# A change to a kernel

A Trainium2 kernel in raw Bass. Each change is traced through the code before it is run; then its result is given, and at the end why.

## The inputs

From the reference program:

~~~python
D_MODEL = 1024
BATCH = 1
SEQ = 1024
DEPTH = 1
DEC_BATCH = 8
DEC_SEQ = 8
PAST_LEN = 8192
PAGE_SIZE = 128
D_MIX = D_MODEL
RG_WIDTH = D_MIX // 2
RG_HEADS = 8
RG_HEAD_DIM = RG_WIDTH // RG_HEADS
CONV_WIDTH = 4
RG_C = 8.0
GLA_WIDTH = D_MIX - RG_WIDTH
GLA_HEADS = 4
GLA_DV = GLA_WIDTH // GLA_HEADS
GLA_DK = GLA_DV // 2
GLA_KEY_WIDTH = GLA_HEADS * GLA_DK
GLA_GATE_RANK = 16
GLA_GATE_NORMALIZER = 16.0
GLA_CHUNK = 32
D_FF = 2816
N_MEM = 256
XA_HEADS = 4
XA_HEAD_DIM = D_MODEL // XA_HEADS
EPS = 1e-6
OFF_RG_X = 0
OFF_RG_Y = OFF_RG_X + RG_WIDTH
OFF_Q = OFF_RG_Y + RG_WIDTH
OFF_K = OFF_Q + GLA_KEY_WIDTH
OFF_V = OFF_K + GLA_KEY_WIDTH
OFF_G = OFF_V + GLA_WIDTH
OFF_A = OFF_G + GLA_WIDTH
D_IN = OFF_A + GLA_GATE_RANK
kernel_name = "hymba_rglru_gla_macaron_memxattn_step"
~~~

The reference program's inputs, by name, type and shape:

~~~text
x_prompt: float32 [1, 1024, 1024]
x_sample: float32 [8, 8, 1024]
cache_mem_k: float32 [8, 256, 4, 256]
cache_mem_v: float32 [8, 256, 4, 256]
state_conv: float32 [8, 3, 512]
state_rglru: float32 [8, 512]
state_gla: float32 [8, 4, 64, 128]
mem_prompt: float32 [1, 256, 1024]
ffn1_norm: float32 [1024]
ffn1_w_gate: float32 [1024, 2816]
ffn1_w_up: float32 [1024, 2816]
ffn1_w_down: float32 [2816, 1024]
mix_norm: float32 [1024]
w_in: float32 [1024, 2576]
conv_w: float32 [4, 512]
conv_b: float32 [512]
rg_w_a: float32 [8, 64, 64]
rg_b_a: float32 [8, 64]
rg_w_x: float32 [8, 64, 64]
rg_b_x: float32 [8, 64]
rg_lambda: float32 [512]
rg_out_norm: float32 [512]
gla_w_a2: float32 [16, 256]
gla_b_a2: float32 [256]
gla_out_norm: float32 [128]
w_out: float32 [1024, 1024]
xattn_norm: float32 [1024]
mem_norm: float32 [1024]
w_cq: float32 [1024, 1024]
w_ck: float32 [1024, 1024]
w_cv: float32 [1024, 1024]
w_co: float32 [1024, 1024]
ffn2_norm: float32 [1024]
ffn2_w_gate: float32 [1024, 2816]
ffn2_w_up: float32 [1024, 2816]
ffn2_w_down: float32 [2816, 1024]
final_norm: float32 [1024]
~~~

## The kernel

This version passes the check below. Parts that the changes do not touch are left out, as marked.

~~~python
from contextlib import ExitStack
import concourse.bass as bass
from concourse import mybir
P = 128
D = 1024
KT = D // P
FF = 2816
FT = FF // P
SEQ, NSEQ, TS = 1024, 8, 8
SAMPLE = NSEQ * TS
TOK = SEQ + SAMPLE
MEM = 256
HEADS = 4
RANK = 16
CH = 32
# ... lines 16 to 18 left out
NMAX = 384
NPROMPT = [384, 384, 256]
TT = NMAX // P
# ... lines 22 to 29 left out
V_BA, V_BX, V_LAM, V_BA2 = 73, 77, 81, 85
NV = 87
C_ONES, C_ID, C_ROW, C_M32, C_M8, C_SCAN, C_SCAN2 = 0, 128, 256, 264, 392, 456, 840
NC_A = 256
NCONST = 1160
# ... lines 35 to 50 left out
        self.kind, self.n, self.groups, self.rows, self.N, self.outs = kind, n, groups, rows, N, outs
# ... lines 52 to 66 left out
    before = list(NORMS.values())
# ... lines 68 to 77 left out
TURN = {}
# ... lines 79 to 162 left out
def program(nc, a, out):
# ... lines 164 to 166 left out
    with ctx:
        def at(name, shape, offset, dtype=F32):
            offset = (offset + 31) // 32 * 32
            size = 4
            for s in shape[1:]:
                size *= s
            assert offset + size <= end, (name, offset + size - end)
            return nc.alloc_sbuf_tensor_at(name, shape, dtype, offset=offset), offset + size
# ... lines 175 to 179 left out
        vec, o = at("vec", [P, NV + 1], o)
        rgc, o = at("rgc", [P, 8, 4], o)
# ... lines 182 to 188 left out
        yb, _ = at("yb", [P, KT, TOK], operands)
# ... lines 190 to 194 left out
        frow, _ = at("frow", [P, 4, TOK], o)
# ... lines 196 to 204 left out
        S, _ = at("S", [P, 8, 2, P], hole_hi)
        qm, q = at("qm", [P, 2, KT, SAMPLE], hole_hi)
        pt0, _ = at("pt0", [P, 2 * HEADS, P], q)
        cmix, q = at("cmix", [P, NCONST - NC_A], hole_lo)
        pt1, _ = at("pt1", [P, 2 * HEADS, P], q)
# ... lines 210 to 214 left out
        pr, _ = at("pr", [P, 2, HEADS, MEM], hole_raw)
# ... lines 216 to 218 left out
        xn_lo, o2 = at("xn_lo", [P, KT, NMAX], o, F32R)
        o = o2
        mo_hi, o2 = at("mo_hi", [P, KT, NMAX], o, F32R)
        B, q = at("B", [P, 2, NMAX], o)
        s0_b, _ = at("s0_b", [P, 2, 2, P], q)
        I, _ = at("I", [P, 4, NMAX], o + 4 * 4 * NMAX)
        o = o2
        mo_lo, o2 = at("mo_lo", [P, KT, NMAX], o, F32R)
        s0_a, _ = at("s0_a", [P, NSEQ - 2, 2, P], o)
        Z, q = at("Z", [P, 2, NMAX], o)
        E_, _ = at("E_", [P, 2, NMAX], q)
        T_, _ = at("T_", [P, 4, NMAX], o + 4 * 4 * NMAX)
        osb, _ = at("osb", [P, 4, NMAX], o + 4 * 4 * NMAX)
        qa, _ = at("qa", [P, KT, NMAX], o)
        o = o2
        region = o
        xbuf, o = at("xbuf", [P, 4, 3 + NMAX], o)
        xs, o = at("xs", [P, 4, NSEQ, 3 + TS], o)
        ybuf, o = at("ybuf", [P, 4, NMAX], o)
        kmem, o2 = at("kmem", [P, KT, MEM], region)
        memx, _ = at("memx", [P, KT, MEM], o2)
        vmem, o2 = at("vmem", [P, 2, D], o2)
        o = max(o, o2)
        union = o
        gg, o = at("gg", [P, 4, NMAX], o)
        vt, o = at("vt", [P, TT, 4 * P], o)
# ... lines 245 to 247 left out
        hcar, o = at("hcar", [P, 4, 1], o)
        h0, o = at("h0", [P, 4, NSEQ], o)
        h0a, o = at("h0a", [P, 4, NSEQ], o)
        hlast, o = at("hlast", [P, 4, 1 + NSEQ], o)
        temps = o
# ... lines 253 to 261 stand in the diff
        mx, o = at("mx", [P, 2, 4, HEADS], o)
        ps = ctx.enter_context(nc.psum_tensor("ps", [P, 8, 512], F32))
        ones, ident = cst[:, C_ONES:C_ONES + P], cst[:, C_ID:C_ID + P]
        def mixc(c0, n):
            return cmix[:, c0 - NC_A:c0 - NC_A + n]
        def sem(name):
# ... lines 268 to 281 left out
        lam_done, wal_done = sem("lam_done"), sem("wal_done")
# ... lines 283 to 286 left out
        kdm_done, max_done, pr_done, ohi_done, qm_done, ss_done, sv_done = [
            sem(k) for k in ("kdm_done", "max_done", "pr_done", "ohi_done", "qm_done", "ss_done", "sv_done")]
# ... lines 289 to 291 left out
        def bank(*key):
            return ps[:, TURN[key][0], :]
        def fill_wait(eng, *key):
            b, used, _ = TURN[key]
            if used:
                eng.wait_ge(bank_free[b], used)
        def full_wait(eng, *key):
            b, _, filled = TURN[key]
# ... lines 300 to 304 left out
        def read_wait(eng, *key):
            b, used, _ = TURN[key]
            eng.wait_ge(bank_free[b], used + 1)
        def tokens(n):
            return slice(OFFS[n], OFFS[n] + NS[n])
        def s0(b):
            return s0_a[:, b] if b < NSEQ - 2 else s0_b[:, b - NSEQ + 2]
        def norm_source(kind, n, q):
# ... lines 313 to 317 left out
            return (memx if kind == "mem" else x)[:, 4 * q:4 * q + 4, slice(0, N) if kind == "mem" else tokens(n)]
        GATE_UP_STEPS = 6 * ITS
        DOWNS = 3 * KT * ITS
        def wait_source(eng, kind, n):
# ... lines 322 to 327 left out
            elif kind == "glo":
                for t in range(TT):
                    for e in range(2):
                        read_wait(eng, "o", n, t, e)
# ... lines 332 to 342 left out
        def _(sp):
# ... lines 344 to 346 left out
            sp.dma_start(cst[:, :], a["consts"][:, 0:NC_A]).then_inc(const_in, 16)
            sp.dma_start(vec[:, 0:NV], a["vectors"]).then_inc(const_in, 16)
# ... lines 349 to 376 left out
            for t in range(MIX_TILES):
                if t == 4:
                    sp.wait_ge(down_done, DOWNS)
                    sp.dma_start(cmix[:, :], a["consts"][:, NC_A:NCONST]).then_inc(mix_in, 16)
# ... lines 381 to 386 left out
                if t == FIRST["memk", 0] + 3:
# ... lines 388 to 390 left out
                    for j in range(4):
                        sp.dma_start(out["conv_s"][:, j, :, :], xs[:, j, :, TS:TS + 3]).then_inc(stored, 16)
# ... lines 393 to 402 left out
                if t == FIRST["memk", 0] + 7:
                    for b in range(NSEQ):
                        read_wait(sp, "kvs", b)
                    read_wait(sp, "kv", 2, 1, 3)
                    sp.dma_start(out["s_s"][:, 0:NSEQ - 2], s0_a[:, :, :, :]).then_inc(states_stored, 16)
                    sp.dma_start(out["s_s"][:, NSEQ - 2:NSEQ], s0_b[:, :, :, :]).then_inc(states_stored, 16)
                    sp.dma_start(out["s_p"], S[:, (SEQ // CH) % 8, :, :]).then_inc(states_stored, 16)
# ... lines 410 to 419 left out
            for n in range(3):
                p = NORMS["fin", n]
                for h in range(2):
                    if h == 0:
                        sp.wait_ge(normed, p.out0 + 1)
                    else:
                        read_wait(sp, "rb", "fin", n, 0)
# ... lines 427 to 430 left out
        def _(pool):
# ... lines 432 to 445 left out
        def _(act):
            chain = [0]
            def link(ins):
                chain[0] += 1
                ins.then_inc(act_chain, 1)
                act.wait_ge(act_chain, chain[0])
            def prep(slot_, uses):
                act.wait_ge(raw_in[slot_], 16 * uses)
                nc.scalar.activation(w_hi_sb[:, slot_, :], raw[:, slot_, :], ACT.Copy).then_inc(w_hi, 1)
# ... lines 455 to 474 left out
            def norm_root(kind, n):
                p = NORMS[kind, n]
                read_wait(act, "st", kind, n)
# ... lines 478 to 482 left out
            def ffn(f):
                kinds = (("ffn1", "mix"), ("ffn2", "fin"))[f]
                def step(q0, s, first):
                    _, n = ffn_step(first, s)
# ... lines 487 to 531 left out
                        if f == 0:
                            for t in range(3):
                                mix_prep(t)
                        norm(kinds[1], 0)
                body(0, True, False)
                with act.Fori(1, ITS - 1) as it:
# ... lines 538 to 549 stand in the diff
                    act.wait_ge(mix_in, 16 * 5)
                    nc.scalar.activation(w_al_hi[:, :, :], R[:, 0, 0:KT * RANK].rearrange("p (k r) -> p k r", k=KT), ACT.Copy)\
                      .then_inc(wal_done, 1)
            def rg_act(n, j):
                N = NS[n]
                if j in (4, 5):
                    if j == 4:
                        act.wait_ge(wal_done, 2)
                    for i in range(4):
                        full_wait(act, "gate", n, 4 * (j - 4) + i)
                        dst, bias = ((R, V_BA), (I, V_BX))[j - 4]
                        ins = nc.scalar.activation(dst[:, i, 0:N], bank("gate", n, 4 * (j - 4) + i)[:, 0:N], ACT.Sigmoid,
                                                   bias=vec[:, bias + i:bias + i + 1])
                        release(ins, "gate", n, 4 * (j - 4) + i)
                if j == 6:
                    act.wait_ge(lam_done, 4)
                    for i in range(8):
                        read_wait(act, "gate", n, i)
                    for i in range(4):
                        nc.scalar.activation(T_[:, i, 0:N], R[:, i, 0:N], ACT.Tanh, scale=rgc[:, 5, i:i + 1])
                if j == 7:
                    for i in range(4):
                        ins = nc.scalar.activation(R[:, i, 0:N], R[:, i, 0:N], ACT.Exp, scale=rgc[:, 6, i:i + 1])
# ... lines 573 to 578 left out
            def gla_act(n):
                N = NS[n]
                read_wait(act, "z", n, 0)
                read_wait(act, "z", n, 1)
                link(nc.scalar.activation(E_[:, :, 0:N], Z[:, :, 0:N], ACT.Abs))
                link(nc.scalar.activation(E_[:, :, 0:N], E_[:, :, 0:N], ACT.Exp, scale=-1.0))
                nc.scalar.activation(E_[:, :, 0:N], E_[:, :, 0:N], ACT.Ln, bias=1.0).then_inc(soft_done, 1)
            def gla_exp(n):
                N = NS[n]
                act.wait_ge(b_out, n + 1)
                nc.scalar.activation(E_[:, :, 0:N], B[:, :, 0:N], ACT.Exp, scale=-1.0 / 16).then_inc(eneg_done, 1)
                act.wait_ge(db_out, n + 1)
                nc.scalar.activation(Z[:, :, 0:N], Z[:, :, 0:N], ACT.Exp, scale=1.0 / 16)
                nc.scalar.activation(B[:, :, 0:N], B[:, :, 0:N], ACT.Exp, scale=1.0 / 16).then_inc(edb_done, 1)
            def gla_gate(n):
                N = NS[n]
                act.wait_ge(evicted, FIRST["gla", n] + 12)
                nc.scalar.activation(gg[:, :, 0:N], gg[:, :, 0:N], ACT.Silu).then_inc(silug_done, 1)
# ... lines 597 to 603 stand in the diff
                for e in range(2):
                    full_wait(act, "o", n, t, e)
                    ins = nc.scalar.activation(osb[:, e:4:2, t * P:t * P + w],
                                               bank("o", n, t, e)[:, 0:2 * P].rearrange("p (a i) -> p a i", a=2)[:, :, 0:w], ACT.Copy)
                    release(ins, "o", n, t, e)
            for n in range(3):
# ... lines 610 to 675 left out
            def softmax(n, t):
# ... lines 677 to 679 left out
                if i >= 2:
                    full_wait(act, "pt", (i - 2) // TT, (i - 2) % TT, 1)
# ... lines 682 to 693 left out
            def out_hi(n, t):
                w = P if NPROMPT[n] > t * P else SAMPLE
                if w == P:
                    for q in range(2):
                        full_wait(act, "pv", n, t, q)
                        nc.scalar.activation(mo_hi[:, 4 * q:4 * q + 4, t * P:t * P + P],
                                             bank("pv", n, t, q)[:, :].rearrange("p (a i) -> p a i", a=4), ACT.Copy).then_inc(ohi_done, 1)
# ... lines 701 to 735 left out
        def _(dve):
            chain = [0]
            def link(ins):
                chain[0] += 1
                ins.then_inc(dve_chain, 1)
                dve.wait_ge(dve_chain, chain[0])
# ... lines 742 to 750 left out
            def norm_diag(kind, n, g):
# ... lines 752 to 755 left out
                nc.vector.tensor_tensor(diag[:, d % 2, 0:p.T, :], ident.rearrange("p (a i) -> p a i", a=1).to_broadcast([P, p.T, P]),
                                        st[:, 2, g * p.T:(g + 1) * p.T].rearrange("p (a i) -> p a i", i=1).to_broadcast([P, p.T, P]),
                                        ALU.mult).then_inc(diag_done, 1)
            def norm_sum(kind, n, q):
# ... lines 760 to 762 left out
                nc.vector.tensor_tensor(sq[:, 0, 0:p.N], sq[:, 0, 0:p.N], sq[:, 1, 0:p.N], ALU.add).then_inc(summed, 1)
# ... lines 764 to 770 left out
            def norm_rows(kind, n, between=None):
# ... lines 772 to 775 left out
                for half in range(p.groups * p.rows // 4):
                    for r in range(4):
# ... lines 778 to 788 left out
                        if row % p.rows == p.rows - 1:
                            release(ins, "rb", kind, n, g)
                            read_wait(dve, "rb", kind, n, g)
# ... lines 792 to 803 left out
                    rows = slice(4 * half, 4 * half + 4)
# ... lines 805 to 837 left out
            def ffn(f):
                G, X, Q = f * GATE_UP_STEPS, f * DOWNS, 3 * KT
                kinds = (("ffn1", "mix"), ("ffn2", "fin"))[f]
                def body(it, first, last=False):
                    q0 = 6 * it
                    for s in range(6):
# ... lines 844 to 860 left out
                        nc.vector.tensor_tensor(hf[:, s % 2, 0:N], sil[:, s % 2, 0:N], ps[:, b + 1, 0:N], ALU.mult).then_inc(h_done, 1)
# ... lines 862 to 868 left out
                    for n in range(3):
                        def add(m):
# ... lines 871 to 874 left out
                            nc.vector.scalar_tensor_tensor(out=x[:, m, tokens(n)], in0=ps[:, m % 4, 0:NS[n]], scalar=0.5,
                                                           in1=x[:, m, tokens(n)], op0=ALU.mult, op1=ALU.add).then_inc(x_added, 1)
                        if last and n == 1:
                            norm_sum(kinds[1], 0, 0)
                        if last and n == 2:
                            norm_head(kinds[1], 0, (1,))
                            for m in range(4):
                                add(m)
                            if f:
                                norm_sum("fin", 1, 0)
                            norm_wait_free(kinds[1], 0)
                            norm_rows(kinds[1], 0, lambda: [add(m) for m in range(4, KT)])
                        else:
                            for m in range(KT):
                                add(m)
                body(0, True)
# ... lines 891 to 910 stand in the diff
                N = NS[n]
                dve.wait_ge(tile_done, t + 1)
                src = ps[:, t % RING, 0:N]
                if kind == "rg":
                    if j < 4:
                        np_ = NPROMPT[n]
                        if n == 2:
                            nc.vector.tensor_copy(xs[:, j, :, 3:3 + TS], ps[:, t % RING, np_:N].rearrange("p (b t) -> p b t", t=TS))
# ... lines 919 to 928 left out
                else:
                    ins = nc.vector.tensor_tensor(x[:, j, tokens(n)], x[:, j, tokens(n)], src, ALU.add)
                ins.then_inc(evicted, 1)
            def evict_values(n):
                t = FIRST["gla", n]
                dve.wait_ge(tile_done, t + 4)
                for i in range(TT):
                    w = min(P, NS[n] - i * P)
                    if w < P:
                        nc.vector.memset(vt[w:P, i, :], 0.0)
                    ins = nc.vector.tensor_copy(vt[0:w, i, :], ps[0:w, i, :])
                ins.then_inc(evicted, 4)
            def rg_conv(n):
# ... lines 942 to 945 left out
                for tap in range(4):
                    for j in range(4):
                        w = vec[:, V_CW + 4 * tap + j:V_CW + 4 * tap + j + 1]
                        parts = [(xc[:, j, 0:np_], xbuf[:, j, tap:tap + np_])]
                        if n == 2:
                            parts.append((xc[:, j, np_:N].rearrange("p (b t) -> p b t", t=TS), xs[:, j, :, tap:tap + TS]))
                        for dst, src in parts:
                            if tap == 0:
                                ins = nc.vector.tensor_scalar(dst, src, w, vec[:, V_CB + j:V_CB + j + 1], ALU.mult, ALU.add)
                            else:
                                ins = nc.vector.scalar_tensor_tensor(out=dst, in0=src, scalar=w, in1=dst, op0=ALU.mult, op1=ALU.add)
                    if tap < 3:
                        link(ins)
                ins.then_inc(conv_done, 1)
                if n < 2:
                    dve.wait_ge(conv_done, n + 1)
                    link(nc.vector.tensor_copy(xbuf[:, :, 0:3], xbuf[:, :, np_:np_ + 3]))
            def rg_vec(n, j):
                N, np_ = NS[n], NPROMPT[n]
                if j == 7:
                    dve.wait_ge(decay_done, n + 1)
                    link(nc.vector.tensor_tensor(I[:, :, 0:N], I[:, :, 0:N], xc[:, :, 0:N], ALU.mult))
                    link(nc.vector.tensor_tensor(xc[:, :, 0:N], R[:, :, 0:N], R[:, :, 0:N], ALU.mult))
                    nc.vector.scalar_tensor_tensor(out=T_[:, :, 0:N], in0=xc[:, :, 0:N], scalar=1.0, in1=T_[:, :, 0:N],
                                                   op0=ALU.add, op1=ALU.mult).then_inc(mult_ready, 1)
                if j == 9:
                    dve.wait_ge(root_mult, n + 1)
                    link(nc.vector.tensor_tensor(I[:, :, 0:N], I[:, :, 0:N], T_[:, :, 0:N], ALU.mult))
                    if n == 2:
                        starts_a = R[:, :, np_:N].rearrange("p j (b t) -> p j b t", t=TS)[:, :, :, 0]
                        starts_u = I[:, :, np_:N].rearrange("p j (b t) -> p j b t", t=TS)[:, :, :, 0]
                        link(nc.vector.tensor_tensor(h0a[:, :, :], starts_a, h0[:, :, :], ALU.mult))
                        link(nc.vector.tensor_tensor(starts_u, starts_u, h0a[:, :, :], ALU.add))
                        link(nc.vector.memset(starts_a, 0.0))
# ... lines 980 to 985 left out
                    else:
                        nc.vector.tensor_copy(hlast[:, :, 0:1], xc[:, :, np_ - 1:np_])
                        nc.vector.tensor_copy(hlast[:, :, 1:], xc[:, :, np_ + TS - 1:N:TS])
                if j == 10:
                    dve.wait_ge(y_done, n + 1)
                    nc.vector.tensor_tensor(I[:, :, 0:N], xc[:, :, 0:N], ybuf[:, :, 0:N], ALU.mult).then_inc(rg_out, 1)
            def low_rank(n):
                N = NS[n]
                full_wait(dve, "low", n)
                ins = nc.vector.tensor_copy(al[:, 0:N], bank("low", n)[0:RANK, 0:N])
                release(ins, "low", n)
            def z_vec(n):
                N = NS[n]
                for j in range(2):
                    full_wait(dve, "z", n, j)
                    ins = nc.vector.tensor_scalar(Z[:, j, 0:N], bank("z", n, j)[:, 0:N], vec[:, V_BA2 + j:V_BA2 + j + 1], None, ALU.add)
# ... lines 1002 to 1004 left out
            def gla_cumsum(n):
                N, np_ = NS[n], NPROMPT[n]
                dve.wait_ge(soft_done, n + 1)
                link(nc.vector.scalar_tensor_tensor(out=Z[:, :, 0:N], in0=Z[:, :, 0:N], scalar=0.0, in1=E_[:, :, 0:N],
                                                    op0=ALU.min, op1=ALU.subtract))
                mask = mixc(C_SCAN2, N) if n == 2 else mixc(C_SCAN, N)
                for j in range(2):
                    ins = nc.vector.tensor_tensor_scan(B[:, j, 0:N], mask, Z[:, j, 0:N], 0.0, ALU.mult, ALU.add)
                ins.then_inc(b_out, 1)
                dve.wait_ge(b_out, n + 1)
                for lo, hi, c in [(0, np_, CH)] + ([(np_, N, TS)] if n == 2 else []):
# ... lines 1016 to 1020 left out
            def gla_scaled(n):
# ... lines 1022 to 1025 left out
                link(nc.vector.tensor_tensor(kd[:, :, 0:N], qk[:, 2:4, 0:N], Z[:, :, 0:N], ALU.mult))
                nc.vector.tensor_tensor(qk[:, 2:4, 0:N], qk[:, 2:4, 0:N], E_[:, :, 0:N], ALU.mult)
                nc.vector.scalar_tensor_tensor(out=qk[:, 0:2, 0:N], in0=qk[:, 0:2, 0:N], scalar=0.125, in1=B[:, :, 0:N],
                                               op0=ALU.mult, op1=ALU.mult).then_inc(qk_out, 1)
            def gla_scores(n, t):
                i = TT * n + t
                prompt = NPROMPT[n] > t * P
                w = P if prompt else SAMPLE
                mask = (mixc(C_M32, P) if prompt else mixc(C_M8, SAMPLE))[0:w, :].rearrange("p (a i) -> p a i", a=1).to_broadcast([w, 2, w])
                for e in range(2):
                    full_wait(dve, "at", n, t, e)
                    if i >= 2:
                        full_wait(dve, "o", (i - 2) // TT, (i - 2) % TT, e)
                    if w < P:
                        nc.vector.memset(AT[w:P, i % 2, 2 * e:2 * e + 2, 0:w], 0.0)
                    ins = nc.vector.tensor_tensor(AT[0:w, i % 2, 2 * e:2 * e + 2, 0:w],
                                                  bank("at", n, t, e)[0:w, 0:2 * w].rearrange("p (a i) -> p a i", a=2), mask, ALU.mult)
                    release(ins, "at", n, t, e)
            def gla_states(n, t, lo=0, hi=P // CH):
                tile = TT * n + t
                for c in range(lo, hi):
                    g = 4 * tile + c
                    full_wait(dve, "kv", n, t, c)
                    if g + 1 >= 8:
                        old = (g + 1 - 8) // 4
                        full_wait(dve, "o", old // TT, old % TT, 1)
                    for p in range(2):
                        for e in range(2):
                            rows = slice(64 * e, 64 * e + 64)
                            col = t * P + (c + 1) * CH - 1
                            ins = nc.vector.scalar_tensor_tensor(
                                out=S[rows, (g + 1) % 8, p, :], in0=S[rows, g % 8, p, :], scalar=B[rows, p, col:col + 1],
# ... lines 1058 to 1068 stand in the diff
                    for p in range(2):
                        for e in range(2):
                            rows = slice(64 * e, 64 * e + 64)
                            col = NPROMPT[2] + TS * b + TS - 1
                            ins = nc.vector.scalar_tensor_tensor(
                                out=s0(b)[rows, p, :], in0=s0(b)[rows, p, :], scalar=B[rows, p, col:col + 1],
                                in1=bank("kvs", b)[rows, (2 * p + e) * P:(2 * p + e + 1) * P], op0=ALU.mult, op1=ALU.add)
                    release(ins, "kvs", b)
            def gla_tile(n, t):
                gla_scores(n, t)
                if NPROMPT[n] > t * P:
                    gla_states(n, t)
            dve.wait_ge(down_done, DOWNS)
            nc.vector.memset(S[:, 0, :, :], 0.0)
            link(nc.vector.memset(xbuf[:, :, 0:3], 0.0))
            for j in range(8):
                evict("rg", 0, j)
            dve.wait_ge(wal_done, 1)
# ... lines 1087 to 1092 stand in the diff
                z_vec(n)
                for j in range(4, 12):
                    evict("gla", n, j)
                    if n < 2 and j in (5, 10):
                        norm_sum("mix", n + 1, j // 10)
                    if j == 6:
# ... lines 1099 to 1122 left out
                    norm_rows("glo", n)
                    evict("rg", n + 1, 6)
                    evict("rg", n + 1, 7)
                    rg_conv(n + 1)
                else:
                    norm_sum("mem", 0, 0)
# ... lines 1129 to 1135 stand in the diff
                    evict("memk", 0, 0)
                    evict("memk", 0, 1)
                    gla_sample_states(0, 4)
                    evict("memk", 0, 2)
                    gla_sample_states(4, NSEQ)
                    evict("memk", 0, 3)
# ... lines 1142 to 1159 left out
            def row_max(n, t):
                w = P if NPROMPT[n] > t * P else SAMPLE
                i = TT * n + t
                for q in range(2):
                    full_wait(dve, "sc", n, t, q)
                    ins = nc.vector.tensor_reduce(mx[0:w, i % 2, 0, 2 * q:2 * q + 2],
                                                  bank("sc", n, t, q)[0:w, :].rearrange("p (a m) -> p a m", a=2), AX.X, ALU.max)
                link(ins)
                nc.vector.tensor_scalar(mx[0:w, i % 2, 1, :], mx[0:w, i % 2, 0, :], -1.0 / 16, None, ALU.mult).then_inc(max_done, 1)
            def normalise(n, t):
                w = P if NPROMPT[n] > t * P else SAMPLE
                i = TT * n + t
                for q in range(2):
                    read_wait(dve, "sc", n, t, q)
                link(nc.vector.reciprocal(mx[0:w, i % 2, 3, :], mx[0:w, i % 2, 2, :]))
                for h in range(HEADS):
                    ins = nc.vector.tensor_scalar(pr[0:w, i % 2, h, :], pr[0:w, i % 2, h, :], mx[0:w, i % 2, 3, h:h + 1], None, ALU.mult)
                ins.then_inc(pr_done, 1)
            def out_lo(n, t):
                w = P if NPROMPT[n] > t * P else SAMPLE
                m = 4 if w == P else 8
                for q in range(2 if w == P else 1):
                    key = ("pv", n, t, q) if w == P else ("ot", 2)
                    dve.wait_ge(ohi_done, 2 * (TT * n + t) + q + 1)
                    ins = nc.vector.tensor_tensor(mo_lo[:, 4 * q:4 * q + m, t * P:t * P + w],
                                                  bank(*key)[:, 0:m * w].rearrange("p (a i) -> p a i", a=m),
                                                  mo_hi[:, 4 * q:4 * q + m, t * P:t * P + w].bitcast(F32), ALU.subtract)
                    release(ins, *key)
            def sample_probs():
                for q in range(2):
                    read_wait(dve, "pt", 2, 2, q)
                link(nc.vector.memset(qm[:, :, :, :], 0.0))
                for b in range(NSEQ):
                    if b >= 2:
                        dve.wait_ge(sv_done, b - 1)
                        link(nc.vector.memset(qm[:, b % 2, :, TS * (b - 2):TS * (b - 1)], 0.0))
                    c = slice(TS * b, TS * b + TS)
                    nc.vector.tensor_copy(qm[:, b % 2, :, c], pt[(3 * TT - 1) % 2][:, :, c]).then_inc(qm_done, 1)
            def sample_queries(lo, hi):
                if lo == 0:
                    dve.wait_ge(evicted, FIRST["cq", 2] + 8)
                    link(nc.vector.memset(qm[:, :, :, :], 0.0))
                for b in range(lo, hi):
                    if b >= 2:
                        dve.wait_ge(ss_done, b - 1)
                        link(nc.vector.memset(qm[:, b % 2, :, TS * (b - 2):TS * (b - 1)], 0.0))
                    c = NPROMPT[2] + TS * b
                    nc.vector.tensor_copy(qm[:, b % 2, :, TS * b:TS * b + TS], qa[:, :, c:c + TS]).then_inc(qm_done, 1)
# ... lines 1208 to 1245 left out
        def _(pe):
# ... lines 1247 to 1282 left out
            def ffn(f):
# ... lines 1284 to 1335 left out
            def tile(t, k4, hi, lo, N, norm_of=None):
# ... lines 1337 to 1339 left out
                for k in range(KT):
                    if norm_of and k in (0, 4):
                        pe.wait_ge(normed, NORMS[norm_of].out0 + k // 4 + 1)
                    c = slice(k * P, k * P + P)
# ... lines 1344 to 1354 left out
            def token_tiles(first, hi, lo, N):
                pe.wait_ge(evicted, first)
                for k4 in range(4):
                    pe.wait_ge(w_lo, FFN_TILES + first + k4 + 1)
                    for kk in range(2):
                        k = 2 * k4 + kk
                        c = slice(kk * 512, kk * 512 + 512)
                        for i in range((N + P - 1) // P):
                            r = slice(i * P, min(N, i * P + P))
# ... lines 1364 to 1368 left out
            def gates(n):
                N = NS[n]
                pe.wait_ge(conv_done, n + 1)
                for j in range(8):
                    fill_wait(pe, "gate", n, j)
                    filled(nc.tensor.matmul(bank("gate", n, j)[:, 0:N], bd[:, j, :], xc[:, j % 4, 0:N], start=True, stop=True), "gate", n, j)
            def low_rank(n):
# ... lines 1376 to 1379 left out
                for k in range(KT):
                    ins = split_mm(bank("low", n)[0:RANK, 0:N], w_al_hi[:, k, :], w_al_lo[:, k, :], xn_hi[:, k, 0:N], xn_lo[:, k, 0:N],
                                   k == 0, k == KT - 1)
                filled(ins, "low", n)
            def decay_logits(n):
                N = NS[n]
                read_wait(pe, "low", n)
                for j in range(2):
                    fill_wait(pe, "z", n, j)
                    filled(nc.tensor.matmul(bank("z", n, j)[:, 0:N], w_a2[:, j * P:j * P + P], al[:, 0:N], start=True, stop=True), "z", n, j)
            def gla_a(n, t):
                prompt = NPROMPT[n] > t * P
                w = P if prompt else SAMPLE
                cols = slice(t * P, t * P + w)
                if t == 0:
                    pe.wait_ge(qk_out, n + 1)
                fill_wait(pe, "kdt", n, t)
                for p in range(2):
                    ins = nc.tensor.transpose(bank("kdt", n, t)[0:w, p * P:p * P + P], kd[:, p, cols], ident)
                filled(ins, "kdt", n, t)
                for e in range(2):
                    rows = slice(64 * e, 64 * e + 64)
                    fill_wait(pe, "at", n, t, e)
                    for p in range(2):
                        ins = nc.tensor.matmul(bank("at", n, t, e)[0:w, p * w:p * w + w], qk[rows, 2 + p, cols], qk[rows, p, cols],
                                               start=True, stop=True)
                    filled(ins, "at", n, t, e)
# ... lines 1407 to 1417 stand in the diff
                w = P if prompt else SAMPLE
                tile = TT * n + t
                for e in range(2):
                    rows = slice(64 * e, 64 * e + 64)
                    fill_wait(pe, "o", n, t, e)
                    read_wait(pe, "at", n, t, e)
                    if prompt:
                        read_wait(pe, "kv", n, t, 2)
                    else:
                        pe.wait_ge(s0_in, 32)
                    dst = bank("o", n, t, e)
                    for p in range(2):
                        h = 2 * p + e
                        nc.tensor.matmul(dst[:, p * P:p * P + w], vt[:, t, h * P:h * P + P], AT[:, tile % 2, 2 * e + p, 0:w],
                                         start=True, stop=False)
                        if prompt:
                            for c in range(P // CH):
                                s = slice(t * P + c * CH, t * P + (c + 1) * CH)
                                ins = nc.tensor.matmul(dst[:, p * P + c * CH:p * P + (c + 1) * CH], S[rows, (4 * tile + c) % 8, p, :],
                                                       qk[rows, p, s], start=False, stop=(c == P // CH - 1))
                        else:
                            for b in range(NSEQ):
                                s = slice(t * P + TS * b, t * P + TS * b + TS)
                                ins = nc.tensor.matmul(dst[:, p * P + TS * b:p * P + TS * b + TS], s0(b)[rows, p, :],
# ... lines 1442 to 1453 stand in the diff
            ffn(0)
            pe.wait_ge(x_added, DOWNS)
            tiles(FIRST["rg", 0], 2, xn_hi, xn_lo, NS[0], ("mix", 0))
            for n in range(3):
                low_rank(n)
                token_tiles(FIRST["gla", n], xn_hi, xn_lo, NS[n])
# ... lines 1460 to 1564 left out
            def attend(n, t):
                prompt = NPROMPT[n] > t * P
                i = TT * n + t
                for q in range(2):
                    read_wait(pe, "pt", n, t, q)
# ... lines 1570 to 1598 left out
            def sample_transpose():
                for q in range(2):
                    read_wait(pe, "pv", 2, 2, q)
                fill_wait(pe, "ot", 2)
                for f in range(KT):
                    ins = nc.tensor.transpose(bank("ot", 2)[:, f * SAMPLE:(f + 1) * SAMPLE],
                                              pr[0:SAMPLE, (3 * TT - 1) % 2, f // 2, (f % 2) * P:(f % 2 + 1) * P], ident[0:SAMPLE, 0:SAMPLE])
                filled(ins, "ot", 2)
            for n in range(3):
# ... lines 1608 to 1624 left out
                for t in range(TT):
                    for q in range(2):
                        if t:
                            read_wait(pe, "sc", n, t, q)
                        if NPROMPT[n] > t * P:
                            read_wait(pe, "pv", n, t, q)
                        elif q == 0:
                            read_wait(pe, "ot", 2)
# ... lines 1633 to 1637 left out
            ffn(1)
# ... lines 1639 to 1642 left out
def kernel(**inputs):
    import numpy as np
    import concourse.bacc as bacc
    from concourse.bass_utils import run_bass_kernel_spmd
    i = {k: np.asarray(v) for k, v in inputs.items()}
    f32 = np.float32
# ... lines 1649 to 1656 left out
    rg, q, k, v, g, low = np.split(w_in, [1024, 1280, 1536, 2048, 2560], axis=1)
    mix_tiles = np.concatenate([tiles(rg), wide(v), tiles(q), tiles(k), tiles(g), tiles(i["w_out"]), tiles(i["w_ck"]), wide(i["w_cv"]),
                                tiles(i["w_cq"]), tiles(i["w_co"])])
    vectors = np.concatenate([cols(i["ffn1_norm"]), cols(i["mix_norm"]), cols(i["mem_norm"]), cols(i["xattn_norm"]), cols(i["ffn2_norm"]),
# ... lines 1661 to 1663 left out
    gates = np.zeros((P, 8, P), f32)
    for j in range(4):
        for h in range(2):
            s = slice(64 * h, 64 * h + 64)
            gates[s, j, s] = i["rg_w_a"][2 * j + h]
            gates[s, 4 + j, s] = i["rg_w_x"][2 * j + h]
    consts = np.zeros((P, NCONST), f32)
# ... lines 1671 to 1677 stand in the diff
    t = np.arange(NS[2])
    consts[:, C_SCAN2:C_SCAN2 + NS[2]] = np.where(t < NPROMPT[2], t % CH != 0, t % TS != 0)
    def heads(s):
        return s.reshape(-1, 2, 2, 64, P).transpose(2, 3, 0, 1, 4).reshape(P, -1, 2, P)
    given = {
        "x": np.concatenate([i["x_prompt"].reshape(SEQ, D), i["x_sample"].reshape(SAMPLE, D)]).T,
        "consts": consts, "vectors": vectors, "gates": gates, "mix_tiles": mix_tiles,
# ... lines 1685 to 1692 left out
    for f in (1, 2):
        given[f"ffn{f}_gate"] = tiles(i[f"ffn{f}_w_gate"])
        given[f"ffn{f}_up"] = tiles(i[f"ffn{f}_w_up"])
        given[f"ffn{f}_down"] = i[f"ffn{f}_w_down"].reshape(FT, P, D)
    nc = bacc.Bacc("TRN2", target_bir_lowering=False, num_devices=1)
    arrays, a, out = {}, {}, {}
    for name, v in given.items():
        arrays[f"in_{name}"] = np.ascontiguousarray(v)
# ... lines 1701 to 1710 left out
    return (y[:SEQ].reshape(1, SEQ, D), y[SEQ:].reshape(NSEQ, TS, D),
# ... lines 1712 to 1714 left out
~~~

## The check

Each version is built for the chip and then run in the instruction-level simulator with its race detector on. The run must end, and the outputs must be finite and agree with the reference within bounds. A version can fail by a data race, a semaphore race, a deadlock, NaN or inf, wrong values, a read of memory that it has not written, or a refusal by the build. The simulator fills memory that was never written with NaN and refuses most reads of bytes that still belong to an earlier tile.

## Change 1, to the kernel above

~~~diff
--- before.py
+++ after.py
@@ -253,9 +253,8 @@
         xc, o = at("xc", [P, 4, NMAX], o)
         R, o = at("R", [P, 4, NMAX], o)
         o2 = temps
-        kdt, o2 = at("kdt", [P, TT, 2 * P], o2)
+        kdt, o2 = at("kdt", [P, 4, 2 * P], o2)
         AT, o2 = at("AT", [P, 2, 4, P], o2)
-        kdm, _ = at("kdm", [P, 4, 2 * P], o2)
         kd, o2 = at("kd", [P, 2, NMAX], o2)
         o = union
         kc, o = at("kc", [P, 3, 2 * D], o)
@@ -538,12 +537,12 @@
                     body(it, False, False)
                 body(ITS - 1, False, True)
             act.wait_ge(const_in, 32)
+            ffn(0)
             lam = vec[:, V_LAM:V_LAM + 4]
             link(nc.scalar.activation(rgc[:, 0, :], lam, ACT.Abs))
             nc.scalar.activation(rgc[:, 1, :], rgc[:, 0, :], ACT.Exp, scale=-1.0).then_inc(lam_done, 1)
             act.wait_ge(lam_done, 2)
             nc.scalar.activation(rgc[:, 3, :], rgc[:, 2, :], ACT.Ln).then_inc(lam_done, 1)
-            ffn(0)
             for t in range(8):
                 mix_prep(FIRST["rg", 0] + t + 3)
                 if t == 4:
@@ -597,7 +596,9 @@
             def gla_keys(n, t):
                 w = min(P, NS[n] - t * P)
                 full_wait(act, "kdt", n, t)
-                ins = nc.scalar.activation(kdt[0:w, t, :], bank("kdt", n, t)[0:w, 0:2 * P], ACT.Copy)
+                mask = mixc(C_ROW + (0 if w == P else 4), 4)
+                for c in range(4):
+                    ins = nc.scalar.activation(kdt[0:w, c, :], bank("kdt", n, t)[0:w, 0:2 * P], ACT.Copy, scale=mask[0:w, c:c + 1])
                 release(ins, "kdt", n, t)
             def gla_outs(n, t):
                 w = min(P, NS[n] - t * P)
@@ -891,20 +892,6 @@
                 with dve.Fori(1, ITS - 1) as it:
                     body(it, False)
                 body(ITS - 1, False, True)
-            dve.wait_ge(lam_done, 1)
-            nc.vector.tensor_scalar(rgc[:, 2, :], rgc[:, 1, :], 1.0, None, ALU.add).then_inc(lam_done, 1)
-            dve.wait_ge(lam_done, 3)
-            link(nc.vector.tensor_scalar(rgc[:, 4, :], rgc[:, 2, :], -1.0, None, ALU.add))
-            link(nc.vector.tensor_scalar(rgc[:, 5, :], rgc[:, 4, :], 0.0, None, ALU.is_equal))
-            link(nc.vector.tensor_tensor(rgc[:, 4, :], rgc[:, 4, :], rgc[:, 5, :], ALU.add))
-            link(nc.vector.tensor_tensor(rgc[:, 3, :], rgc[:, 3, :], rgc[:, 5, :], ALU.add))
-            link(nc.vector.reciprocal(rgc[:, 6, :], rgc[:, 4, :]))
-            link(nc.vector.tensor_tensor(rgc[:, 3, :], rgc[:, 3, :], rgc[:, 6, :], ALU.mult))
-            link(nc.vector.tensor_tensor(rgc[:, 3, :], rgc[:, 3, :], rgc[:, 1, :], ALU.mult))
-            link(nc.vector.tensor_scalar(rgc[:, 4, :], vec[:, V_LAM:V_LAM + 4], -1.0, 0.0, ALU.mult, ALU.max))
-            link(nc.vector.tensor_tensor(rgc[:, 3, :], rgc[:, 3, :], rgc[:, 4, :], ALU.add))
-            link(nc.vector.tensor_scalar(rgc[:, 5, :], rgc[:, 3, :], 8.0, None, ALU.mult))
-            nc.vector.tensor_scalar(rgc[:, 6, :], rgc[:, 3, :], -8.0, None, ALU.mult).then_inc(lam_done, 1)
             ffn(0)
             def evict(kind, n, j):
                 t = FIRST[kind, n] + j
@@ -1058,11 +1045,6 @@
                                 in1=bank("kv", n, t, c)[rows, (2 * p + e) * P:(2 * p + e + 1) * P], op0=ALU.mult, op1=ALU.add)
                     release(ins, "kv", n, t, c)
                     read_wait(dve, "kv", n, t, c)
-            def gla_sample_keys():
-                read_wait(dve, "kdt", 2, 2)
-                for b in range(4):
-                    ins = nc.vector.tensor_scalar(kdm[0:SAMPLE, b, :], kdt[0:SAMPLE, 2, :], mixc(C_ROW, 4)[0:SAMPLE, b:b + 1], None, ALU.mult)
-                ins.then_inc(kdm_done, 1)
             def gla_sample_states(lo, hi):
                 for b in range(lo, hi):
                     full_wait(dve, "kvs", b)
@@ -1087,6 +1069,20 @@
             nc.vector.tensor_tensor(w_al_lo[:, :, :], R[:, 0, 0:KT * RANK].rearrange("p (k r) -> p k r", k=KT),
                                     w_al_hi[:, :, :].bitcast(F32), ALU.subtract).then_inc(wal_done, 1)
             rg_conv(0)
+            dve.wait_ge(lam_done, 1)
+            nc.vector.tensor_scalar(rgc[:, 2, :], rgc[:, 1, :], 1.0, None, ALU.add).then_inc(lam_done, 1)
+            dve.wait_ge(lam_done, 3)
+            link(nc.vector.tensor_scalar(rgc[:, 4, :], rgc[:, 2, :], -1.0, None, ALU.add))
+            link(nc.vector.tensor_scalar(rgc[:, 5, :], rgc[:, 4, :], 0.0, None, ALU.is_equal))
+            link(nc.vector.tensor_tensor(rgc[:, 4, :], rgc[:, 4, :], rgc[:, 5, :], ALU.add))
+            link(nc.vector.tensor_tensor(rgc[:, 3, :], rgc[:, 3, :], rgc[:, 5, :], ALU.add))
+            link(nc.vector.reciprocal(rgc[:, 6, :], rgc[:, 4, :]))
+            link(nc.vector.tensor_tensor(rgc[:, 3, :], rgc[:, 3, :], rgc[:, 6, :], ALU.mult))
+            link(nc.vector.tensor_tensor(rgc[:, 3, :], rgc[:, 3, :], rgc[:, 1, :], ALU.mult))
+            link(nc.vector.tensor_scalar(rgc[:, 4, :], vec[:, V_LAM:V_LAM + 4], -1.0, 0.0, ALU.mult, ALU.max))
+            link(nc.vector.tensor_tensor(rgc[:, 3, :], rgc[:, 3, :], rgc[:, 4, :], ALU.add))
+            link(nc.vector.tensor_scalar(rgc[:, 5, :], rgc[:, 3, :], 8.0, None, ALU.mult))
+            nc.vector.tensor_scalar(rgc[:, 6, :], rgc[:, 3, :], -8.0, None, ALU.mult).then_inc(lam_done, 1)
             for n in range(3):
                 low_rank(n)
                 evict_values(n)
@@ -1129,7 +1125,6 @@
                     gla_tile(n, 1)
                     norm_head("mem", 0, (1,))
                     gla_tile(n, 2)
-                    gla_sample_keys()
                     norm_wait_free("mem", 0)
                     norm_rows("mem", 0)
                     dve.wait_ge(stored, 16 * 6)
@@ -1407,11 +1402,10 @@
                 if prompt:
                     read_wait(pe, "kdt", n, t)
                     for c in range(P // CH):
-                        rows = slice(c * CH, c * CH + CH)
                         fill_wait(pe, "kv", n, t, c)
                         for p in range(2):
-                            ins = nc.tensor.matmul(bank("kv", n, t, c)[:, 2 * p * P:2 * (p + 1) * P], kdt[rows, t, p * P:p * P + P],
-                                                   vt[rows, t, 2 * p * P:2 * (p + 1) * P], start=True, stop=True)
+                            ins = nc.tensor.matmul(bank("kv", n, t, c)[:, 2 * p * P:2 * (p + 1) * P], kdt[:, c, p * P:p * P + P],
+                                                   vt[:, t, 2 * p * P:2 * (p + 1) * P], start=True, stop=True)
                         filled(ins, "kv", n, t, c)
             def gla_b(n, t):
                 prompt = NPROMPT[n] > t * P
@@ -1442,12 +1436,12 @@
                                                        qk[rows, p, s], start=False, stop=(b == NSEQ - 1))
                     filled(ins, "o", n, t, e)
             def gla_sample_kv(lo, hi):
-                pe.wait_ge(kdm_done, 1)
+                read_wait(pe, "kdt", 2, 2)
                 for b in range(lo, hi):
                     rows = slice(32 * (b // 4), 32 * (b // 4) + 32)
                     fill_wait(pe, "kvs", b)
                     for p in range(2):
-                        ins = nc.tensor.matmul(bank("kvs", b)[:, 2 * p * P:2 * (p + 1) * P], kdm[rows, b % 4, p * P:p * P + P],
+                        ins = nc.tensor.matmul(bank("kvs", b)[:, 2 * p * P:2 * (p + 1) * P], kdt[rows, b % 4, p * P:p * P + P],
                                                vt[rows, 2, 2 * p * P:2 * (p + 1) * P], start=True, stop=True)
                     filled(ins, "kvs", b)
             pe.wait_ge(const_in, 32)
@@ -1671,7 +1665,8 @@
     r, c = np.arange(P)[:, None], np.arange(P)[None, :]
     consts[:, C_ONES:C_ONES + P] = 1
     consts[:, C_ID:C_ID + P] = r == c
-    consts[:, C_ROW:C_ROW + 4] = r // TS % 4 == np.arange(4)
+    consts[:, C_ROW:C_ROW + 4] = r // CH == np.arange(4)
+    consts[:, C_ROW + 4:C_ROW + 8] = r // TS % 4 == np.arange(4)
     consts[:, C_M32:C_M32 + P] = (r // CH == c // CH) & (r <= c)
     consts[:, C_M8:C_M8 + SAMPLE] = ((r // TS == c // TS) & (r <= c))[:, 0:SAMPLE]
     consts[:, C_SCAN:C_SCAN + NMAX] = np.arange(NMAX) % CH != 0
~~~

### Trace

1. The hunks in order.
- SBUF: `kdt` goes from `[P, TT, 2 * P]` to `[P, 4, 2 * P]`, `kdm` goes, and `AT` and `kd` shift.
- ACT: `ffn(0)` now precedes the `rgc` block with its `lam_done` increments and wait.
- `gla_keys` writes four masked copies into `kdt[0:w, c, :]`, with a `[w, 1]` scale from `cmix`.
- DVE: the `lam_done` block leaves its place before `ffn(0)`.
- DVE: `gla_sample_keys` and its `kdm_done` increment go.
- DVE: the lambda block returns after `rg_conv(0)`.
- DVE: the call `gla_sample_keys()` goes.
- PE: the prompt kv matmuls read all 128 rows of `kdt[:, c]` and `vt[:, t]`.
- PE: `gla_sample_kv` waits on `kdt` 2,2 and reads `kdt[rows, b % 4]`.
- Host: columns `C_ROW` to `C_ROW + 3` become a chunk mask, and `C_ROW + 4` to `C_ROW + 7` hold the sample mask.

2. Space. From `temps`, `kdt` is 4·256·4 = 4096 bytes, `AT` 4096 and `kd` 2·384·4 = 3072, ending at 11264. Before, `kdm` ended at 3072 + 4096 + 4096 = 11264 too. `xc` and `R` together take 12288 bytes from the place printed just above, so nothing grows past the old end.

3. Does the overlay meet new live data? `kdt` (0 to 4096) lies in `xc` (0 to 6144), `AT` straddles `xc` and `R`, and `kd` lies in `R`. The old offsets put each over the same neighbours. `rg_conv(n + 1)` writes `xc` after `gla_states` has executed `full_wait(dve, "kv", n, t, c)` for the prompt chunks, so the matmuls reading `kdt` have ended. In the other direction, `gla_keys` waits on a transpose of `kd`, which follows `qk_out`, which DVE raises in `gla_scaled`, placed after its `xc` work as far as the printed order shows. The sample matmuls read `vt` and `kdt` together; the writers of the unioned `kc` are left out.

4. `kdt` lost its tile index: can ACT overwrite chunk data that PE still reads? Take tile (0,1). ACT executes `full_wait(act, "kdt", 0, 1)`, raised by the transposes in `gla_a(0, 1)`. PE issues those after the kv matmuls of `gla_a(0, 0)`. The Trainium skill's TensorE page states that matmuls start and complete in program order, and a transpose is a matmul. So the signal implies the earlier reads are over. The same holds for (1,1) and for the last, (2,2), behind the kv matmuls of (2,1). That one transpose wait closes the reuse.

5. Masks. For a prompt tile `w` is 128 and `mixc(C_ROW, 4)` keeps rows 32c to 32c+31. Summing all 128 rows then equals the old 32-row product, because the other rows are zero and `vt` is fully written there. For (2,2), `w` is min(128, 320 − 256) = 64; the columns at offset 4 hold `r // 8 % 4 == arange(4)`. For b = 0 PE reads rows 0 to 31, slot 0, nonzero for rows 0 to 7; for b = 4 it reads rows 32 to 63, slot 0, rows 32 to 39; for b = 7, slot 3, rows 56 to 63. All rows are below 64, so all were written. Columns 256 to 263 end just before `C_M32` at 264. The values are right.

6. Operands of the new ACT instruction. The input is PSUM, the output SBUF, and the scale a per-partition SBUF pointer, which the ScalarE page allows. ACT has waited on `mix_in` for 80 before its `wal_done` increment, well ahead of `gla_keys`. Whether 80 covers the `cmix` transfer depends on left-out loads, so that stays open on the printed text.

7. `kdm_done`: its only printed increment is removed, and its only printed wait, `pe.wait_ge(kdm_done, 1)`, goes with it. The replacement `read_wait(pe, "kdt", 2, 2)` is met by the release on the fourth copy of `gla_keys(2, 2)`. The order of the four copies on ACT is a strict FIFO. No orphan wait is left.

8. The moved lambda block: who raises `lam_done` to 2, and what must that engine pass first? ACT after the change:
- `ffn(0)`, which includes `mix_prep(t)` for t = 0, 1, 2;
- Abs, then Exp with `.then_inc(lam_done, 1)`, value 1;
- `act.wait_ge(lam_done, 2)`;
- Ln, value 3;
- then the loop `for t in range(8)`, with `mix_prep(FIRST["rg", 0] + t + 3)` and, under `if t == 4`, `act.wait_ge(mix_in, 16 * 5)` and the `w_al_hi` copy with `.then_inc(wal_done, 1)`.

9. DVE after the change: `ffn(0)`, `dve.wait_ge(down_done, DOWNS)`, two memsets, `evict("rg", 0, j)` for j = 0 to 7, `dve.wait_ge(wal_done, 1)`, the `w_al_lo` subtraction, which brings `wal_done` to 2, `rg_conv(0)`, then `dve.wait_ge(lam_done, 1)` and the `tensor_scalar` that raises `lam_done` to 2.

10. Run by hand: ACT finishes `ffn(0)`, raises `lam_done` to 1 and stops at `lam_done >= 2`. The second increment belongs to DVE, behind `dve.wait_ge(wal_done, 1)`. At that point `wal_done` is 0. Could DVE's own increment meet it? It is attached to the subtraction after that wait, so no. The other printed increment is ACT's `w_al_hi` copy at t = 4 of the loop, behind the wait where ACT stands. Each engine holds the signal the other awaits.

11. The stall may even come sooner on DVE. Only mix tiles 0 to 2 have been prepared by ACT, and tiles 3 to 7 are prepared in the blocked loop, so the eviction of `rg` tile 3 would probably lack `tile_done`. The left-out body of `tile` decides that, but the cycle in step 10 needs no such detail. Before the change the block stood ahead of `ffn(0)` on both engines, so the exchange 1, 2, 3 finished without touching `wal_done`.

12. Weighing. The single-buffered `kdt`, the masks and the overlay hold on the printed lines. The fault is the asymmetric move: ACT waits for `lam_done` 2 before it produces `wal_done` 1, while DVE waits for `wal_done` 1 before it produces `lam_done` 2. This occurs on every schedule and comes before any GLA code runs. The forecast is a hang after the first FFN.

Verdict before the run: it deadlocks (chance of passing: 3 in 100).

### Result

The version deadlocked.

~~~text
DeadlockException: Deadlock detected!
simulate(): machine quiescent with 55 timeline(s) still parked — deadlock:
  core 0 I-199: parked on SemWait { wait: SyncWait { sync_type: semaphore, id: 107, ant_name: Some("w_lo"), wait_mode: sem_ge_imm, wait_value: Some(70), wait_reg: None }, receive_overhead_ns: 0 }
  core 0 I-2539: parked on SemWait { wait: SyncWait { sync_type: semaphore, id: 123, ant_name: Some("tile_done"), wait_mode: sem_ge_imm, wait_value: Some(4), wait_reg: None }, receive_overhead_ns: 7 }
  core 0 I-6184: parked on SemWait { wait: SyncWait { sync_type: semaphore, id: 107, ant_name: Some("w_lo"), wait_mode: sem_ge_imm, wait_value: Some(70), wait_reg: None }, receive_overhead_ns: 29 }
[cut]
~~~

## Trying a fix

Steps 10 and 11 found this. `tile_done` 4 is DVE's wait for `rg` tile 3, and `w_lo` 70 is likely that tile's unprepared weights; ACT's `lam_done` 2 wait is in the cut part. Placing ACT's block after its `mix_prep` loop breaks the cycle and keeps DVE's move.

~~~diff
--- before.py
+++ after.py
@@ -539,9 +539,4 @@
             act.wait_ge(const_in, 32)
             ffn(0)
-            lam = vec[:, V_LAM:V_LAM + 4]
-            link(nc.scalar.activation(rgc[:, 0, :], lam, ACT.Abs))
-            nc.scalar.activation(rgc[:, 1, :], rgc[:, 0, :], ACT.Exp, scale=-1.0).then_inc(lam_done, 1)
-            act.wait_ge(lam_done, 2)
-            nc.scalar.activation(rgc[:, 3, :], rgc[:, 2, :], ACT.Ln).then_inc(lam_done, 1)
             for t in range(8):
                 mix_prep(FIRST["rg", 0] + t + 3)
@@ -550,4 +545,9 @@
                     nc.scalar.activation(w_al_hi[:, :, :], R[:, 0, 0:KT * RANK].rearrange("p (k r) -> p k r", k=KT), ACT.Copy)\
                       .then_inc(wal_done, 1)
+            lam = vec[:, V_LAM:V_LAM + 4]
+            link(nc.scalar.activation(rgc[:, 0, :], lam, ACT.Abs))
+            nc.scalar.activation(rgc[:, 1, :], rgc[:, 0, :], ACT.Exp, scale=-1.0).then_inc(lam_done, 1)
+            act.wait_ge(lam_done, 2)
+            nc.scalar.activation(rgc[:, 3, :], rgc[:, 2, :], ACT.Ln).then_inc(lam_done, 1)
             def rg_act(n, j):
                 N = NS[n]
~~~

ACT now prepares tiles 3 to 10 and raises `wal_done` before it waits for `lam_done` 2, so DVE can pass its evictions and `rg_conv(0)` and answer. The new risk is a left-out wait in `mix_prep` for tile 10 that needs DVE progress beyond the lambda block; a lookahead of three makes that unlikely. The hang also hid the masked `kdt` copies and their reuse, which look sound. A pass is likely. Chance of passing: 84 in 100.

The patched version passed the check.

The run confirms that moving ACT's block below its `mix_prep` loop cures the hang and that the rest of change 1 passes with it; it was not run on a chip. ACT's Abs and Exp now also stand behind the loop. DVE's block just after its `ffn(0)` would be another place to mend, not run. Tying `w_lo` 70 to tile 3, and the `mix_prep` lookahead, rested on left-out lines. That the cut part of the message holds ACT's `lam_done` 2 wait follows from the code; it is not shown.

## Why change 1 failed

The deciding rule comes from the code: a wait must not precede, on its own engine, work on which the awaited increment depends. Before the change both engines finished the `lam_done` exchange ahead of `ffn(0)`, so no mix tile and no `wal_done` lay between its parts. After it, ACT's wait for `lam_done` 2 stands ahead of its preparation of mix tiles 3 to 10, while DVE must pass `tile_done` 4 and then `wal_done` 1 before it raises `lam_done` to 2. A chip would hang too; the Trainium skill's page "Debugging Trainium Hangs" names unsatisfiable semaphore waits.

The trace in hindsight. The forecast was right: the version hung after the first FFN. Steps 8 to 10 found the cycle between ACT and DVE, and step 11 predicted the place where it shows. DVE therefore stands before the `wal_done` wait that steps 10 and 12 put foremost; that cycle is real in program order but is not the first to bind. Step 11 rested partly on the left-out body of `tile`. Step 6 left the `cmix` load open, and step 3 the writers of `kc`. The patched version touches none of the `kdt`, mask or overlay lines, and its pass supports steps 2 to 7 in the simulator only.

To carry over. When a multi-step semaphore exchange between two engines is moved past other work, list what each engine must finish before each increment. Check that no wait stands ahead of work, such as weight preparation, on which the other engine's increment depends, directly or through a third engine.
